# A change to a kernel

A Trainium2 kernel in raw Bass. Each change is traced through the code before it is run; then its result is given, and at the end why.

## The inputs

From the reference program:

~~~python
D_MODEL = 1024
BATCH = 1
SEQ = 256
DEPTH = 2
GRID_W = 64
CTX_LEN = 256
N_MIXERS = 2
N_POOL_LAYERS = (DEPTH + 1) // 2
N_DELTA_LAYERS = DEPTH // 2
NORM_EPS = 1e-6
POOL_WINDOWS = (2, 4, 8, 16)
N_POOL_GROUPS = 4
POOL_GROUP = D_MODEL // N_POOL_GROUPS
DN_HEADS = 8
DN_HEAD_DIM = D_MODEL // DN_HEADS
DN_CONV = 5
DN_CHUNK = 64
PEER_HEADS = 8
PEER_KEY_DIM = 256
PEER_N_KEYS = 128
PEER_N_EXPERTS = PEER_N_KEYS ** 2
PEER_TOPK = 16
PEER_BLOCK = 128
kernel_name = "hybrid_pool_deltanet_peer_dit"
_drawn_inputs = setup_inputs
def setup_inputs(seed: int = 0) -> dict:
    key = jax.random.key(seed)
    ks = jax.random.split(key, 24)
    D = D_MODEL
    f32 = jnp.float32
    nrm = lambda k, shape, s: jax.random.normal(k, shape, f32) * s
    dt = jnp.exp(jax.random.uniform(ks[13], (N_DELTA_LAYERS, 2, DN_HEADS), f32,
                                    minval=float(np.log(1e-3)), maxval=float(np.log(1e-1))))
    return {
        "x": nrm(ks[0], (BATCH, SEQ, D), 1.0),
        "c": nrm(ks[1], (BATCH, D), 1.0),
        "ctx": nrm(ks[2], (BATCH, CTX_LEN, D), 1.0),
        "c_ctx": nrm(ks[3], (D,), 1.0),
        "mod_w": nrm(ks[4], (DEPTH, D, 6 * D), 0.5 * D ** -0.5),
        "mod_b": nrm(ks[5], (DEPTH, 6 * D), 0.02),
        "norm1_g": 1.0 + nrm(ks[6], (DEPTH, D), 0.02),
        "norm2_g": 1.0 + nrm(ks[7], (DEPTH, D), 0.02),
        "pool_w": nrm(ks[8], (N_POOL_LAYERS, N_POOL_GROUPS, POOL_GROUP, POOL_GROUP), POOL_GROUP ** -0.5),
        "pool_scale": 1.0 + nrm(ks[9], (N_POOL_LAYERS, D), 0.1),
        "dn_w_in": nrm(ks[10], (N_DELTA_LAYERS, D, 4 * D + 4 * DN_HEADS), D ** -0.5),
        "dn_conv_w": nrm(ks[11], (N_DELTA_LAYERS, DN_CONV, 3 * D), DN_CONV ** -0.5),
        "dn_a_log": jnp.log(jax.random.uniform(ks[12], (N_DELTA_LAYERS, 2, DN_HEADS), f32, minval=1.0, maxval=16.0)),
        "dn_dt_bias": dt + jnp.log(-jnp.expm1(-dt)),
        "dn_norm_g": 1.0 + nrm(ks[14], (N_DELTA_LAYERS, DN_HEAD_DIM), 0.02),
        "dn_w_out": nrm(ks[15], (N_DELTA_LAYERS, D, D), D ** -0.5),
        "peer_wq": nrm(ks[16], (DEPTH, D, PEER_HEADS * PEER_KEY_DIM), D ** -0.5),
        "peer_keys": nrm(ks[17], (DEPTH, PEER_HEADS, 2, PEER_N_KEYS, PEER_KEY_DIM // 2), (PEER_KEY_DIM // 2) ** -0.5),
        "peer_u": nrm(ks[18], (DEPTH, PEER_N_EXPERTS, D), D ** -0.5),
        "peer_v": nrm(ks[19], (DEPTH, PEER_N_EXPERTS, D), 0.5),
        "final_g": 1.0 + nrm(ks[20], (D,), 0.02),
    }
def setup_inputs(seed=0):
    import zlib
    import numpy as np
    out = dict(_drawn_inputs(seed))
    spreads = {}
    factors = {'ctx': 3.055,
     'c_ctx': 4.378,
     'norm1_g': 4.146,
     'norm2_g': 3.287,
     'dn_norm_g': 8.0,
     'final_g': 2.952}
    for name, (base, spread) in spreads.items():
        noise = np.random.default_rng([zlib.crc32(name.encode()), seed]).standard_normal(out[name].shape)
        drawn = base * np.exp(spread * noise) if base else spread * noise
        out[name] = __import__('jax').numpy.asarray(drawn.astype(out[name].dtype))
    for name, factor in factors.items():
        out[name] = (out[name] * factor).astype(out[name].dtype)
    return out
~~~

## The kernel

This version passes the check below. Parts that the changes do not touch are left out, as marked.

~~~python
from contextlib import ExitStack
import numpy as np
import concourse.bass as bass
import concourse.mybir as mybir
F32 = mybir.dt.float32
F32R = mybir.dt.float32r
BF16 = mybir.dt.bfloat16
U32 = mybir.dt.uint32
I32 = mybir.dt.int32
ACT = mybir.ActivationFunctionType
ALU = mybir.AluOpType
AX = mybir.AxisListType
P = 128
D = 1024
NC = D // P
T = 256
DEPTH = 2
# ... lines 18 to 21 left out
HEADS = 8
TOPK = 16
NKEYS = 128
NT = T // P
NQ = 2 * HEADS
NE = NKEYS
NMOD = 6 * NC
MOD_RING = 8
GRP = 512
# ... lines 31 to 37 stand in the diff
AHEAD = 2
# ... lines 39 to 56 left out
NORM_PICK = (96, 22)
# ... lines 58 to 67 stand in the diff
    return 38 + KV_STEP * j
def build(nc, a, out):
    ctx = ExitStack()
    with ctx:
        def sb(name, shape, dt=F32):
            return ctx.enter_context(nc.sbuf_tensor(name, shape, dt))
        def sem(name):
            return ctx.enter_context(nc.semaphore(name))
# ... lines 76 to 80 left out
        h_hi = sb("h_hi", [P, NC, T], F32R)
        h_lo = sb("h_lo", [P, NC, T], F32R)
        hi_all, lo_all = (sb(x, [P, RING, NC, P], F32R) for x in ("hi", "lo"))
        hi, lo = ([x[:, i] for i in range(RING)] for x in (hi_all, lo_all))
        mods = sb("mods", [P, DEPTH, NMOD, 2])
        ident = sb("ident", [P, P])
        iota = sb("iota", [P, NCAND])
        cols = sb("cols", [P, 5])
        eps, one, eps_q, inv_d, w_q = (cols[:, i:i + 1] for i in range(5))
# ... lines 90 to 93 left out
        mark = sb("mark", [P, 16])
# ... lines 95 to 98 left out
        flat = buf[:, :, :].rearrange("p b t -> p (b t)")
        def region(block, shape, dt=F32):
            n = int(np.prod(shape))
            if dt == BF16:
                n //= 2
            v = flat[:, block * T:block * T + n]
            if dt != F32:
                v = v.bitcast(dt)
            names = "abc"[:len(shape)]
            if len(shape) > 1:
                v = v.rearrange(f"p ({' '.join(names)}) -> p {' '.join(names)}",
                                **{c: s for c, s in zip(names[1:], shape[1:])})
            return v
# ... lines 112 to 118 left out
        res = [region(0, (NC, T)), region(116, (NC, T))]
        sq = region(84, (NC, T))
        hn = region(92, (NC, T))
        nrm = region(100, (NC, T))
# ... lines 123 to 134 left out
        norm_sq = [sq, sq, x_pool, region(16, (NC, T))]
# ... lines 136 to 138 left out
        norm_std = [std, std, region(31, (T,)), region(29, (T,))]
# ... lines 140 to 146 stand in the diff
                names = "abcd"[:len(shape)]
# ... lines 148 to 150 left out
        cw = in_g4(40, 5, 3 * HEADS)
        w_ab = in_g4(160, NC, 4 * HEADS)
        ab_c = in_g4(416, 3, 4 * HEADS)
        glog = in_g4(512, 4, 4 * HEADS)
# ... lines 155 to 158 left out
        CH = P // 2
        NV = 2 * HEADS
        state = [at(29696 + 1024 * d, HEADS, P) for d in range(2)]
# ... lines 162 to 196 left out
        c_WT = lo_f[:, 1024:3072].rearrange("p (c d h i) -> p c d h i", c=2, d=2, h=HEADS)
        c_UM = at(2048, 2, HEADS, P)
        c_KG = at(20480, 2, HEADS, P)
# ... lines 200 to 224 left out
        ytok = region(16, (NT, D))
        sq_c = hn_c = region(16, (NC, T))
# ... lines 227 to 232 left out
        late_tiles = [region(b, (D,)) for b in (64, 68, 72, 76, 88, 124)]
        late_sums = region(110, (MOD_TILES[1],))
        c_late = region(112, (D,))
# ... lines 236 to 238 left out
        pY = ctx.enter_context(nc.psum_tensor("pY", [P, 4, 512], F32))
        pS_pair = ctx.enter_context(nc.psum_tensor("pS", [P, 2, 512], F32))
        pG_pair = ctx.enter_context(nc.psum_tensor("pG", [P, 2, 512], F32))
        pS = [pS_pair[:, i] for i in range(2)]
        pG = [pG_pair[:, i] for i in range(2)]
# ... lines 244 to 258 stand in the diff
        q_weight = w_q[:, :].to_broadcast([P, P])
# ... lines 260 to 263 left out
        evacuated = sem("evacuated")
# ... lines 265 to 281 left out
        mod_in = [sem(f"mod_in{i}") for i in range(MOD_RING)]
# ... lines 283 to 290 left out
        mod_tile_used = sem("mod_tile_used")
        dve = sem("dve")
        squares = sem("squares")
        squares_folded = sem("squares_folded")
        squares_summed = sem("squares_summed")
        mean_sq = sem("mean_sq")
        std_ready = sem("std_ready")
        normed = sem("normed")
        pool_mm = sem("pool_mm")
        res_ready = sem("res_ready")
        h_split = sem("h_split")
        h_hi_ready = sem("h_hi_ready")
# ... lines 303 to 308 left out
        fin_ready = sem("fin_ready")
        y_tok = sem("y_tok")
        y_chan = sem("y_chan")
# ... lines 312 to 325 left out
        c_up = pS_pair[:, :, :].rearrange("p a b -> p (a b)")
# ... lines 327 to 334 left out
        c_late_up = sem("c_late_up")
        ab_mm = sem("ab_mm")
        tap_first = sem("tap_first")
# ... lines 338 to 368 left out
        kg = sem("kg")
# ... lines 370 to 372 left out
        e_sb = sem("e_sb")
# ... lines 374 to 376 left out
        u_mm = sem("u_mm")
        u_sb = sem("u_sb")
        ws_mm = sem("ws_mm")
        vn = sem("vn")
        ds_mm = sem("ds_mm")
        s_upd = sem("s_upd")
# ... lines 383 to 389 left out
        o_scaled = sem("o_scaled")
# ... lines 391 to 396 stand in the diff
        K2 = KD + NKV + NIN + NC
        E2 = 2 * NQ
# ... lines 399 to 403 left out
            def loop(self, i, per):
                self.base, self.i, self.per, self.start = self.n, i, per, self.n
            def end(self, trips):
                assert self.n - self.base == self.per, (self.n - self.base, self.per)
                self.n, self.base = self.base + self.per * trips, None
            def link(self, ins):
                self.mark(ins)
                self.wait()
            def mark(self, ins):
                self.n += 1
                ins.then_inc(self.s, 1)
            def wait_but_one(self):
                self.eng.wait_ge(self.s, (self.n if self.base is None else self.i * self.per + self.n) - 1)
            def wait(self):
                self.eng.wait_ge(self.s, self.n if self.base is None else self.i * self.per + self.n)
        @block.sync
        def _(sp):
# ... lines 421 to 441 left out
            def stream(k0, d0, n_blocks):
                with sp.Fori(0, n_blocks // RING) as n:
                    for j in range(RING):
# ... lines 445 to 456 stand in the diff
            def stream_conv():
# ... lines 458 to 470 stand in the diff
                loads += [(q_pick(j - RING - AHEAD) + 2, 1, j) for j in range(RING + AHEAD, NQ + RING)]
                loads += [(X_ADDS[3] + 1, 1, j) for j in range(AHEAD, RING + AHEAD)]
# ... lines 473 to 479 left out
                        sp.dma_start(mod_tile, a["mod_tiles"][k]).then_inc(mod_tile_in, 16)
# ... lines 481 to 495 left out
        def _(act):
            s = nc.scalar
            tables = [0]
            def preload(func):
                s.activation(table[:, tables[0] % 10:tables[0] % 10 + 1], eps[:, :], func)
                tables[0] += 1
            act.wait_ge(ready, 3)
            act.wait_ge(cvec_in, 16)
# ... lines 504 to 511 stand in the diff
                if k == 1 or k > 3:
                    act.wait_ge(normed, (1, None, None, k, k, k, 8)[k - 1])
                s.activation(norm_std[k] if k < 4 else std_c if k == 4 else std, norm_bank(k), ACT.Sqrt,
                             bias=eps[:, :]).then_inc(std_ready, 1)
            def split_hi(n, k0, j):
                k = RING * n + (k0 + j) if n is not None else k0 + j
                slot = (k0 + j) % RING
                rounds = (k0 + j) // RING + 1
                act.wait_ge(raw_in[slot], (n + rounds) * 16 if n is not None else 16 * rounds)
                act.wait_ge(block_done, k + 1)
                s.copy(hi[slot][:, :, :], raw[slot][:, :, :]).then_inc(hi_ready, 1)
            def h_high(src, q):
                s.copy(h_hi[:, 4 * q:4 * q + 4, :], src[:, 4 * q:4 * q + 4, :]).then_inc(h_hi_ready, 1)
            def context_step(i):
# ... lines 526 to 572 left out
                for b in range(2):
# ... lines 574 to 579 left out
                    for q in range(2):
# ... lines 581 to 585 left out
                        if i == UW[b] + q + 6:
                            act.wait_ge(u_mm, 2 * b + q + 1)
# ... lines 588 to 593 stand in the diff
                        for d in range(2):
                            ins = s.copy(state[d][:, 4 * q:4 * q + 4, :], scan_bank(q, d).rearrange("p (h i) -> p h i", h=4))
# ... lines 596 to 772 left out
            def early_z(j):
                act.wait_ge(block_done, KZ + j + 1 + RING)
                s.copy(zs[:, j:j + 1, :], pS[j % 2][:, 0:T].unsqueeze(1)).then_inc(evacuated, 1)
            def cond_row():
# ... lines 777 to 791 stand in the diff
                act.wait_ge(gl_e, 4)
                s.activation(gtmp[:, 2:4], gtmp[:, 2:4], ACT.Ln, bias=one[:, :]).then_inc(gl_e, 1)
# ... lines 794 to 807 stand in the diff
                if b % 2 == 0:
# ... lines 809 to 899 left out
        def _(ve):
# ... lines 901 to 956 left out
            def norm(k, x, layer, sub, which):
                ve.wait_ge(std_ready, k + 1)
                link(v.reciprocal(inv_std, std))
                link(v.tensor_tensor(hn, x, inv_std.unsqueeze(1).to_broadcast([P, NC, T]), ALU.mult))
                for c in range(NC):
                    ins = v.tensor_scalar(nrm[:, c, :], hn[:, c, :], mods[:, layer, (3 * sub + 1) * NC + c, which:which + 1],
                                          mods[:, layer, 3 * sub * NC + c, which:which + 1], ALU.mult, ALU.add)
                ins.then_inc(normed, 1)
            def add_branch(x, ps_of, layer, sec, which, signal, c0=0, c1=NC):
                for c in range(c0, c1):
# ... lines 967 to 974 stand in the diff
                return pY[:, c // 2, (c % 2) * T:(c % 2) * T + T]
# ... lines 976 to 1059 left out
            def decay(f, part):
                t = slice(2 * f, 2 * f + 2)
# ... lines 1062 to 1070 stand in the diff
                    link(v.tensor_scalar(gl, gl, 0.0, None, ALU.max))
                    v.memset(mark[:, 8:9], 0.0).then_inc(gl_x, 1)
                else:
                    ve.wait_ge(gl_e, 3 + 2 * f)
                    link(v.tensor_tensor(gl, gl, gx, ALU.add))
                    link(v.tensor_tensor(gl, gl, rows(2), ALU.mult))
                    link(v.tensor_scalar(gl, gl, -1.0, None, ALU.mult))
                    log_beta = gl.rearrange("p t (d k h) -> p t d k h", d=2, k=2)[:, :, :, 1]
                    v.tensor_copy(lb_b[:, t, 0], log_beta[:, :, 0])
                    for k in range(2):
                        ins = v.tensor_copy(lb_b[:, 2 * f + k, 1], log_beta[:, 1 - k, 1])
                    link(ins)
                    v.memset(mark[:, 5:6], 0.0).then_inc(gl_done, 1)
# ... lines 1084 to 1094 left out
            def context_step(i):
# ... lines 1096 to 1153 left out
                for b in range(2):
# ... lines 1155 to 1175 left out
                    if i == UW[b] - 1:
                        ve.wait_ge(ex_ready, b + 1)
                        ve.wait_ge(beta_in, 1)
                        for gi, (d, q) in enumerate(GROUPS):
                            g = HEADS * d + 4 * q
                            ve.wait_ge(e_mm, 20 * b + 16 + gi + 1)
# ... lines 1182 to 1187 stand in the diff
                    context_update(0, 1, 0)
# ... lines 1189 to 1194 left out
            def context_vn(b, st):
# ... lines 1196 to 1202 stand in the diff
                    cc, _ = half(st, d)
# ... lines 1204 to 1210 stand in the diff
                u0, n0 = NT * HEADS * g, NPICK * g
# ... lines 1212 to 1214 left out
                def pick_step(u, i, u0=u0):
# ... lines 1216 to 1220 left out
                    elif i == 1:
                        for lo_, hi_, nb in RECTS:
                            o = cand[:, OFF[lo_]:OFF[lo_] + (hi_ - lo_) * nb].rearrange("p (a b) -> p a b", b=nb)
                            ins = v.scalar_tensor_tensor(o, top[2][:, u, lo_:hi_].unsqueeze(2).to_broadcast([P, hi_ - lo_, nb]), float(NKEYS),
# ... lines 1225 to 1324 left out
            def h_low(k, src):
                for q in range(2):
                    c = slice(4 * q, 4 * q + 4)
                    ve.wait_ge(h_hi_ready, 2 * k + q + 1)
                    v.tensor_tensor(h_lo[:, c, :], src[:, c, :], h_hi[:, c, :].bitcast(F32), ALU.subtract).then_inc(h_split, 4)
# ... lines 1330 to 1336 left out
            def late_mod(k, row):
                buf = k % len(late_tiles)
# ... lines 1339 to 1387 stand in the diff
            ve.wait_ge(mod_ready, 6)
            scale = mods[:, 1, 4 * NC:5 * NC, 0]
# ... lines 1390 to 1595 left out
            for f in range(2):
                ve.wait_ge(h_hi_ready, 2 * 5 + f + 1)
                for c in range(4 * f, 4 * f + 4):
                    v.scalar_tensor_tensor(h_lo[:, c, :], nrm[:, c, :], mods[:, 1, 3 * NC + c, 0:1], h_hi[:, c, :].bitcast(F32),
# ... lines 1600 to 1606 stand in the diff
            ve.wait_ge(fin_ready, 7)
# ... lines 1608 to 1614 left out
        def _(pool):
# ... lines 1616 to 1628 left out
            def context_step(i):
# ... lines 1630 to 1638 left out
                for b in range(2):
# ... lines 1640 to 1646 left out
                    for d in range(2):
                        if i == (PREP + 37, SCAN[0] + 16)[b] + 3 * d:
# ... lines 1649 to 1652 left out
                            ins = g_.tensor_tensor(c_KG[:, d], c_KT[:, BODIES[b][1][d]], ex[:, b, d, 1].unsqueeze(2).to_broadcast([P, HEADS, P]), ALU.mult)
                            if d:
                                ins.then_inc(kg, 1)
            def gather_rows(g, table):
                for i in range(NPICK):
# ... lines 1658 to 1664 left out
                    g_.indirect_dma_start(rows_uv[n % ROW_RING].rearrange("p a d -> p (a d)"), None, table,
                                          bass.IndirectOffsetOnAxis(expert[:, i:i + 1].bitcast(U32), 0)).then_inc(row_in[n % ROW_RING], 16)
            keys_of(0, 1)
# ... lines 1668 to 1676 stand in the diff
                    for j in range(RING):
# ... lines 1678 to 1708 left out
        def _(pe):
# ... lines 1710 to 1727 left out
            def to_channels(*groups):
                for m in groups:
# ... lines 1730 to 1732 left out
                    for q in range(GRP // P):
                        t_.matmul(pG[0][:, 8 * m + 2 * q:8 * m + 2 * q + 2], row[m % 2][:, q * P:(q + 1) * P], both_parts,
                                  start=True, stop=True, skip_group_check=True).then_inc(mods_T, 1)
            def norm(k):
# ... lines 1737 to 1743 stand in the diff
                for r in range(NT):
# ... lines 1745 to 1796 left out
            def s_block(n, k0, e0, j, out, banks, split=None):
                slot = (k0 + j) % RING
                pe.wait_ge(lo_ready, RING * n + (k0 + j + 1 + RING) if n is not None else k0 + j + 1 + RING)
                pe.wait_ge(evacuated, RING * n + (e0 + j + 3 - banks) if n is not None else e0 + j + 3 - banks)
                for c in range(NC):
                    if split is not None:
                        pe.wait_ge(h_split, NC * split + c + 1)
                    t_.matmul(out, hi[slot][:, c, :], h_hi[:, c, :], start=(c == 0), stop=False)
                    t_.matmul(out, hi[slot][:, c, :], h_lo[:, c, :], start=False, stop=False)
                    mm = t_.matmul(out, lo[slot][:, c, :], h_hi[:, c, :], start=False, stop=(c == NC - 1))
                mm.then_inc(block_done, 1)
                return mm
            def conv_blocks(k, e, nb):
                with pe.Fori(0, nb // RING) as n:
                    for j in range(RING):
                        s_block(n, k, e, j, pY[:, j, 0:T], RING)
            def s_blocks(k, e, nb):
# ... lines 1814 to 1836 stand in the diff
                for r in range(NT):
# ... lines 1838 to 1876 left out
                for b in range(2):
# ... lines 1878 to 1899 left out
                    for lv in range(5):
                        if i == LEVELS[b] + LEVEL_STEP * lv:
                            if lv == 0:
# ... lines 1903 to 1908 stand in the diff
                                    pe.wait_ge(e_sb, 16 * b + 4 * (lv - 1) + gi + 1)
                                for hh in range(4):
                                    for r in HALVES:
                                        mm = mm1(c_banks[gi][r, CH * hh:CH * hh + CH], c_BE[b][r, g + hh, :], c_EE[r, g + hh, 1, :])
                                mm.then_inc(rp, 1)
                        if i == LEVELS[b] + LEVEL_STEP * lv + 2:
# ... lines 1915 to 1920 stand in the diff
                                        mm = mm1(c_banks[gi][r, T + CH * hh:T + CH * hh + CH], *((e, x) if lv < 4 else (x, e)))
                                mm.then_inc(e_mm, 1)
                    for q in range(2):
# ... lines 1924 to 1931 left out
                        if i == UW[b] + q + 4:
                            pe.wait_ge(wt_sb, 2 * b + q + 1)
                            for d in range(2):
                                for hh in range(4):
                                    for st in range(2):
# ... lines 1937 to 1942 stand in the diff
                if i == SCAN[0] + 3:
# ... lines 1944 to 1950 left out
            def context_ws(b, st):
                pe.wait_ge(u_sb, 2 * b + 2)
                pe.wait_ge(wt_sb, 2 * b + 2)
                pe.wait_ge(s_upd, 4 * b + 2 * st + 1)
                for q in range(2):
# ... lines 1956 to 1973 stand in the diff
                if q:
                    pe.wait_ge(fin_ready, 1)
# ... lines 1976 to 1979 left out
            def sparse_peer(g, k0, e0, split):
# ... lines 1981 to 2017 left out
                for i in range(NPICK):
# ... lines 2019 to 2060 left out
                    if g < 2 and i == NORM_PICK[g]:
                        pe.wait_ge(scores_read, HEADS * (g + 1))
                        pe.wait_ge(res_ready, 6)
                        norm(3 + g)
# ... lines 2065 to 2079 stand in the diff
                for i in range(2, 4):
                    for h in range(HEADS):
                        mm = t_.matmul(pG[1][:, P + HEADS * i + h:P + HEADS * i + h + 1], k_sq[1][:, h, (i % 2) * P:(i % 2 + 1) * P], inv_d[:, :],
# ... lines 2083 to 2091 stand in the diff
            for j in range(AHEAD):
# ... lines 2093 to 2294 left out
            pe.wait_ge(squares_summed, 1)
# ... lines 2296 to 2302 stand in the diff
def blocks_of(m):
# ... lines 2304 to 2318 left out
    for lv in range(1, 6):
# ... lines 2320 to 2337 left out
    bias = np.stack([x["dn_dt_bias"][0], np.zeros((2, HEADS), np.float32)], 1).reshape(-1)
# ... lines 2339 to 2350 left out
        "mod_tiles": f(np.concatenate([x["mod_w"][0][:, MOD_TILE0 * P:], x["mod_w"][1]], 1).T.reshape(-1, P, NC, P).transpose(0, 1, 3, 2).reshape(-1, P, D)),
# ... lines 2352 to 2370 left out
~~~

## The check

Each version is built for the chip and then run in the instruction-level simulator with its race detector on. The run must end, and the outputs must be finite and agree with the reference within bounds. A version can fail by a data race, a semaphore race, a deadlock, NaN or inf, wrong values, a read of memory that it has not written, or a refusal by the build. The simulator fills memory that was never written with NaN and refuses most reads of bytes that still belong to an earlier tile. The race detector takes semaphore waits and drains, with what follows from them, as order. Queue order serves between TensorE's matmuls and transposes, except in the row-tile case below; on another engine it does not order a compute instruction's write after an earlier compute instruction's read, whatever the distance. It also counts as data races, when nothing orders them, two engines on one PSUM bank and 32-partition quadrant, reads included; two matmuls from different row tiles of one tiling mode into one bank and quadrant; and two Pool instructions in which different Q7 cores both read or both write the same 16 partitions, the cores being counted from each operand's start partition. A wait on an engine's compute instruction covers its earlier compute instructions. Most reads of SBUF or PSUM bytes last written under another tensor's name are refused, padding included.

## Change 1, to the kernel above

~~~diff
--- before.py
+++ after.py
@@ -31,7 +31,6 @@
 N_GRP = 6 * D // GRP
 FRONT_GRP = 10
 MOD_TILES = (26, 30)
-MOD_TRIP = 3
 MOD_TILE0 = 5 * NC
 NIN = 4 * NC
 RING = 4
@@ -58,10 +57,12 @@
 KV_STEP = 5
 PREP = 133
 LEVEL_STEP = 6
-LEVELS = (157, 210)
-UW = (187, 240)
-SCAN = (196, 249)
-GAP_TILES = 12
+LEVELS = (157, 212)
+UW = (187, 241)
+SCAN = (196, 250)
+GAP_TILES = 4
+PAIR_TILES = (0, 3) + (2,) * 9 + (5,)
+X_HALF = {"turn": 207, "add": (210, 211), "square": 213, "mean": 217, "root": 219, "inverse": 221, "scale": 222, "shift": (233, 234), "high": 249, "low": 253}
 def q_pick(j):
     return TOPK * (HEADS - 1 + j // 2) + 22 + 4 * (j % 2)
 def kv_pick(j):
@@ -140,7 +141,11 @@
         conv_x = region(8, (3 * HEADS, T))
         zs = region(32, (HEADS, T))
         conv_k, conv_v = region(96, (HEADS, T)), region(116, (HEADS, T))
-        sq_x = region(32, (NC, T))
+        HALF = [slice(0, P), slice(P, T)]
+        xh_sq = [region(96, (NC, P)), region(32, (NC, P))]
+        xh_hat = [region(100, (NC, P)), region(36, (NC, P))]
+        xh_norm = [region(96, (NC, P)), region(40, (NC, P))]
+        xh_std = [flat[:, 29536:29536 + P], region(44, (P,))]
         def in_g4(off, *shape):
             v = g4_all[:, off:off + int(np.prod(shape))]
             if len(shape) > 1:
@@ -244,15 +249,21 @@
         banks = [pS[0], pS[1], pG[0], pG[1]]
         c_banks = [pY[:, 0], pY[:, 1], pG[0], pG[1]]
         def norm_bank(k):
-            return (pG[1] if k < 2 else pY[:, 3] if k < 5 else pS[1] if k == 5 else pG[0])[:, 0:T]
+            return (pG[1] if k < 2 else pY[:, 3] if k < 5 else pG[0])[:, 0:T]
+        def x_turned(r, c):
+            return (pS[c // 4] if r else pY[:, c // 4])[:, P * (c % 4):P * (c % 4) + P]
+        x_mean_bank = [pG[1][:, T:T + P], pY[:, 3, 0:P]]
+        ab_bank = [pY[:, 2, 0:4 * HEADS], pG[1][:, 96:96 + 4 * HEADS]]
         def by_head(bank):
             return bank.rearrange("p (h i) -> p h i", h=HEADS)
         def four(bank):
             return bank[:, 0:T].rearrange("p (h i) -> p h i", h=4)
         def level_out(gi):
             return c_banks[gi][:, T:2 * T].rearrange("p (h i) -> p h i", h=4)
-        def scan_bank(q, d):
-            return c_banks[2 * (1 - q) + d]
+        def scan_bank(q, d, last=False):
+            return pG[d] if last else c_banks[2 * (1 - q) + d]
+        def ws_bank(q, last=False):
+            return pG[q] if last else c_banks[q]
         def context_conv(j):
             return (conv_k if j < HEADS else conv_v)[:, j % HEADS]
         ones_mean = inv_d[:, :].to_broadcast([P, P])
@@ -391,6 +402,13 @@
         o_T = sem("o_T")
         o_norm = sem("o_norm")
         y_res = sem("y_res")
+        x_chan = sem("x_chan")
+        x_res = sem("x_res")
+        x_sq = sem("x_sq")
+        x_mean = sem("x_mean")
+        x_std = sem("x_std")
+        x_normed = sem("x_normed")
+        x_hi = sem("x_hi")
         block = ctx.enter_context(nc.Block())
         KD = 2 * L0
         NKV = 2 * HEADS
@@ -445,12 +463,10 @@
                         sp.wait_ge(lo_ready, RING * n + (k0 + j + 1))
                         sp.dma_start(raw[j][:, :, :], a["blocks"][bass.ds(RING * n + (d0 + j), 1)]
                                      .rearrange("o p c e -> p (o c) e")).then_inc(raw_in[j], 16)
-            def late_mods(trip):
-                for j in range(MOD_TRIP):
-                    k = MOD_TRIP * trip + j
-                    if k >= len(late_tiles):
-                        sp.wait_ge(mod_tile_used, MOD_TILES[0] + k - len(late_tiles) + 1)
-                    sp.dma_start(late_tiles[k % len(late_tiles)], a["mod_tiles"][MOD_TILES[0] + k]).then_inc(mod_in[k % len(late_tiles)], 16)
+            def late_tile(k):
+                if k >= len(late_tiles):
+                    sp.wait_ge(mod_tile_used, MOD_TILES[0] + k - len(late_tiles) + 1)
+                sp.dma_start(late_tiles[k % len(late_tiles)], a["mod_tiles"][MOD_TILES[0] + k]).then_inc(mod_in[k % len(late_tiles)], 16)
             def conv_block(b):
                 sp.wait_ge(lo_ready, KD + b + 1)
                 sp.dma_start(raw[b % RING][:, :, :], a["blocks"][W_IN + HEADS + b if b < NKV else W_IN + b - NKV]).then_inc(raw_in[b % RING], 16)
@@ -458,13 +474,15 @@
                 for b in range(RING, NKV + RING):
                     conv_block(b)
                 sp.wait_ge(row_used, 2 * NPICK)
-                for trip in range(GAP_TILES // MOD_TRIP):
-                    late_mods(trip)
-                for trip in range(3 * HEADS // RING):
-                    if trip:
-                        for j in range(RING):
-                            conv_block(NKV + RING * trip + j)
-                    late_mods(GAP_TILES // MOD_TRIP + trip)
+                used_at = [0, 0, 1, 2] + [2 * p + 3 for p, n in enumerate(PAIR_TILES) for _ in range(n)]
+                ring = len(late_tiles)
+                loads = [(used_at[k - ring] if k >= ring else -RING, 0, k) for k in range(MOD_TILES[1])]
+                loads += [(b - RING - 1, 1, b) for b in range(RING, 3 * HEADS)]
+                for _, kind, k in sorted(loads):
+                    if kind:
+                        conv_block(NKV + k)
+                    else:
+                        late_tile(k)
             def peer_stream():
                 sp.wait_ge(scores_done, HEADS)
                 loads = [(3 * TOPK + TOPK * (n // 2) + 6 + 5 * (n % 2), 0, n) for n in range(MOD_TILES[0])]
@@ -504,8 +522,8 @@
             s.activation(small[:, 128:128 + 2 * NC], c_vec, ACT.Silu).then_inc(silu_done, 1)
             def norm(k, x, wait):
                 wait()
-                s.activation(norm_sq[k] if k < 4 else sq_c if k == 4 else sq_x if k == 5 else sq, x, ACT.Square).then_inc(squares, 1)
-                if k not in (2, 3, 4, 5):
+                s.activation(norm_sq[k] if k < 4 else sq_c if k == 4 else sq, x, ACT.Square).then_inc(squares, 1)
+                if k not in (2, 3, 4):
                     norm_root(k)
             def norm_root(k):
                 act.wait_ge(mean_sq, k + 1)
@@ -588,6 +606,22 @@
                             for st in range(2):
                                 ins = s.copy(c_UM[:, st, 4 * q:4 * q + 4, :], c_banks[2 * q + st].rearrange("p (h t) -> p h t", h=4))
                             ins.then_inc(u_sb, 1)
+                if i == X_HALF["square"]:
+                    act.wait_ge(x_res, 1)
+                    s.activation(xh_sq[0], res[0][:, :, HALF[0]], ACT.Square).then_inc(x_sq, 1)
+                if i == X_HALF["root"]:
+                    act.wait_ge(x_mean, 1)
+                    s.activation(xh_std[0], x_mean_bank[0], ACT.Sqrt, bias=eps[:, :]).then_inc(x_std, 1)
+                    preload(ACT.Gelu)
+                if i == X_HALF["high"]:
+                    act.wait_ge(u_mm, 4)
+                    act.wait_ge(kg, 2)
+                    act.wait_ge(x_normed, 1)
+                    s.copy(h_hi[:, :, HALF[0]], xh_norm[0]).then_inc(x_hi, 1)
+                for j in range(AHEAD):
+                    if i == X_HALF["high"] + 2 + j:
+                        act.wait_ge(u_mm, 4)
+                        split_hi(None, KD + NKV, j)
                 if i == SCAN[0] + 2:
                     for q in range(2):
                         act.wait_ge(ds_mm, q + 1)
@@ -777,15 +811,24 @@
                 act.wait_ge(c_late_in, 16)
                 act.wait_ge(std_ready, 6)
                 s.copy(c_up, c_late).then_inc(c_late_up, 1)
-            for j in range(AHEAD):
-                split_hi(None, KD + NKV, j)
-            norm(5, res[0], lambda: act.wait_ge(fin_ready, 3))
-            norm_root(5)
+            def x_square(f):
+                c = slice(4 * f, 4 * f + 4)
+                return s.activation(xh_sq[1][:, c], res[0][:, c, HALF[1]], ACT.Square)
+            def x_high(f):
+                c = slice(4 * f, 4 * f + 4)
+                s.copy(h_hi[:, c, HALF[1]], xh_norm[1][:, c]).then_inc(h_hi_ready, 1)
+            preload(ACT.Sqrt)
+            act.wait_ge(x_res, 2)
+            x_square(0).then_inc(x_sq, 1)
+            act.wait_ge(fin_ready, 3)
+            x_square(1).then_inc(squares, 1)
+            act.wait_ge(mean_sq, 6)
+            s.activation(xh_std[1], x_mean_bank[1], ACT.Sqrt, bias=eps[:, :]).then_inc(std_ready, 1)
+            act.wait_ge(x_normed, 2)
+            x_high(0)
+            act.wait_ge(normed, 6)
+            x_high(1)
             cond_row()
-            act.wait_ge(kg, 2)
-            act.wait_ge(normed, 6)
-            for q in range(2):
-                h_high(nrm, q)
             def decay_logs():
                 act.wait_ge(gl_x, 2)
                 s.activation(gtmp[:, 2:4], gtmp[:, 2:4], ACT.Exp).then_inc(gl_e, 1)
@@ -794,14 +837,15 @@
             def key_squares():
                 act.wait_ge(silu_c, NKV // RING + 2 * HEADS // RING)
                 s.activation(k_sq[1], conv_x[:, HEADS:2 * HEADS], ACT.Square).then_inc(l2_sq, 1)
-            conv_blocks(KD + NKV, E2 + NKV, 0, conv_x, 3 * HEADS, (decay_logs, lambda: None), key_squares)
+            conv_blocks(KD + NKV, E2 + NKV, 0, conv_x, 3 * HEADS, (lambda: act.wait_ge(ds_mm, 8), decay_logs), key_squares)
             for j in range(AHEAD):
                 split_hi(None, KZ, j + AHEAD)
-                early_z(j)
             act.wait_ge(l2_mm, 2)
             act.wait_ge(gl_done, 2)
             s.activation(logs[:, 2:4], pG[1][:, P + 16:P + 32].rearrange("p (a h) -> p a h", a=2), ACT.Ln, bias=eps[:, :], scale=float(D)).then_inc(logs_in, 1)
             preload(ACT.Exp)
+            for j in range(AHEAD):
+                early_z(j)
             act.wait_ge(tabs_built, 2)
             s.activation(beta[:, 2:4], lb_b[:, 2:4], ACT.Exp).then_inc(beta_in, 1)
             def prepare(b, ph):
@@ -967,8 +1011,24 @@
                     i = v.scalar_tensor_tensor(x[:, c, :], ps_of(c), mods[:, layer, sec * NC + c, which:which + 1],
                                                x[:, c, :], ALU.mult, ALU.add)
                 i.then_inc(signal, 1)
-            def y_moved(c):
-                return (pS[0], pS[1], pY[:, 2], pY[:, 3])[c // 2][:, (c % 2) * T:(c % 2) * T + T]
+            def x_residual(r, f):
+                for c in range(4 * f, 4 * f + 4):
+                    x = res[0][:, c, HALF[r]]
+                    ins = v.scalar_tensor_tensor(x, x_turned(r, c), mods[:, 0, 5 * NC + c, 0:1], x, ALU.mult, ALU.add)
+                return ins
+            def x_inverse(r):
+                link(v.reciprocal(xh_std[r], xh_std[r]))
+            def x_scale(r):
+                link(v.tensor_tensor(xh_hat[r], res[0][:, :, HALF[r]], xh_std[r].unsqueeze(1).to_broadcast([P, NC, P]), ALU.mult))
+            def x_shift(r, f):
+                for c in range(4 * f, 4 * f + 4):
+                    ins = v.tensor_scalar(xh_norm[r][:, c], xh_hat[r][:, c], mods[:, 1, NC + c, 0:1], mods[:, 1, c, 0:1], ALU.mult, ALU.add)
+                return ins
+            def x_low(r, c, signal, n):
+                v.tensor_tensor(h_lo[:, c, HALF[r]], xh_norm[r][:, c], h_hi[:, c, HALF[r]].bitcast(F32), ALU.subtract).then_inc(signal, n)
+            def x_logs(r):
+                ve.wait_ge(ab_mm, 2 + r)
+                link(v.tensor_tensor(glog[:, 2 + r], ab_bank[r], ab_c[:, 0], ALU.mult))
             def y_half(c):
                 return pS[c // 2 % 2][:, (c % 2) * T:(c % 2) * T + T]
             def y_chunk(c):
@@ -1062,9 +1122,12 @@
                 gl, gx = glog[:, t], gtmp[:, t]
                 rows = lambda i: ab_c[:, i:i + 1, :].to_broadcast([P, 2, 4 * HEADS])
                 if part == 0:
-                    ve.wait_ge(ab_mm, f + 1)
-                    ab = (pG[1][:, 64:128] if f else pY[:, 3, 0:64]).rearrange("p (a b) -> p a b", a=2)
-                    link(v.tensor_tensor(gl, ab, rows(0), ALU.mult))
+                    if f == 0:
+                        ve.wait_ge(ab_mm, 1)
+                        ab = pY[:, 3, 0:64].rearrange("p (a b) -> p a b", a=2)
+                        link(v.tensor_tensor(gl, ab, rows(0), ALU.mult))
+                    else:
+                        x_logs(1)
                     link(v.tensor_tensor(gl, gl, rows(1), ALU.add))
                     ch.mark(v.scalar_tensor_tensor(gx, gl, -1.0, gl, ALU.mult, ALU.min))
                     ch.wait()
@@ -1182,6 +1245,24 @@
                             per_row = lambda x: x[:, 4 * q:4 * q + 4].unsqueeze(2).to_broadcast([P, 4, CH])
                             v.tensor_tensor(c_X[:, g:g + 4, :], level_out(gi), per_row(ex[:, b, d, 0]), ALU.mult)
                             v.tensor_tensor(c_BE[b][:, g:g + 4, :], level_out(gi), per_row(beta[:, b, d]), ALU.mult).then_inc(ew, 1)
+                for f in range(2):
+                    if i == X_HALF["add"][f]:
+                        ve.wait_ge(x_chan, 1)
+                        ins = x_residual(0, f)
+                        if f:
+                            ins.then_inc(x_res, 1)
+                    if i == X_HALF["shift"][f]:
+                        ins = x_shift(0, f)
+                        if f:
+                            ins.then_inc(x_normed, 1)
+                if i == X_HALF["inverse"]:
+                    ve.wait_ge(x_std, 1)
+                    x_inverse(0)
+                if i == X_HALF["scale"]:
+                    x_scale(0)
+                if i == X_HALF["low"]:
+                    ve.wait_ge(x_hi, 1)
+                    x_low(0, slice(0, NC), x_hi, 1)
                 if i == SCAN[0] + 5:
                     context_vn(0, 1)
                 if i == SCAN[0] + 8:
@@ -1196,7 +1277,7 @@
                 for q in range(2):
                     ve.wait_ge(ws_mm, 4 * b + 2 * st + q + 1)
                     x = c_UM[:, st, 4 * q:4 * q + 4, :]
-                    v.tensor_tensor(x, x, c_banks[q].rearrange("p (h t) -> p h t", h=4), ALU.subtract).then_inc(vn, 3 if b + q == 0 else 1)
+                    v.tensor_tensor(x, x, ws_bank(q, b + st == 2).rearrange("p (h t) -> p h t", h=4), ALU.subtract).then_inc(vn, 3 if b + q == 0 else 1)
             def context_update(b, st, q):
                 ve.wait_ge(ds_mm, 4 * b + 2 * st + q + 1)
                 for d in range(2):
@@ -1204,7 +1285,7 @@
                     for hh in range(4):
                         h = 4 * q + hh
                         ins = v.scalar_tensor_tensor(state[d][:, h, :], state[d][:, h, :], ex[:, b, d, 2 + cc, h:h + 1],
-                                                     scan_bank(q, d)[:, P * hh:P * hh + P], ALU.mult, ALU.add)
+                                                     scan_bank(q, d, b + st == 2)[:, P * hh:P * hh + P], ALU.mult, ALU.add)
                 ins.then_inc(s_upd, 1)
             def sparse_peer(g, k0, after=None):
                 val, pos = top[0], top[1]
@@ -1339,49 +1420,54 @@
                 ve.wait_ge(mod_in[buf], 16 * (front_rounds + k // len(late_tiles) + 1))
                 v.scalar_tensor_tensor(late_tiles[buf], row, 1.0, late_tiles[buf], ALU.mult, ALU.mult,
                                        accum_out=late_sums[:, k:k + 1]).then_inc(mod_tile_used, 1)
+            for f in range(2):
+                ve.wait_ge(x_chan, 2 + f)
+                x_residual(1, f).then_inc(fin_ready if f else x_res, 1)
             context_update(1, 0, 1)
+            x_logs(0)
+            ve.wait_ge(std_ready, 6)
+            x_inverse(1)
+            x_scale(1)
+            for f in range(2):
+                x_shift(1, f).then_inc(normed if f else x_normed, 1)
+            for f in range(2):
+                ve.wait_ge(h_hi_ready, 2 * 3 + f + 1)
+                x_low(1, slice(4 * f, 4 * f + 4), h_split, 4)
             context_vn(1, 1)
-            ve.wait_ge(y_chan, 3)
-            add_branch(res[0], y_moved, 0, 5, 0, fin_ready)
-            for q in range(2):
-                context_update(1, 1, q)
             ve.wait_ge(c_late_in, 16)
-            late_mod(0, c_late)
-            norm(5, res[0], 1, 0, 0)
-            for k in range(1, 5):
+            for k in range(GAP_TILES - 1):
                 late_mod(k, c_late)
-            h_low(3, nrm)
-            decay(1, 0)
-            for k in range(5, GAP_TILES):
-                late_mod(k, c_late)
-            def conv_section(c0, w0, dst, nb):
-                with ve.Fori(0, nb // (2 * RING)) as n:
-                    ch.loop(n, 2 * RING * 3)
-                    for p in range(RING):
-                        for i in (0, 1, 3, 4):
-                            for j in (2 * p, 2 * p + 1):
-                                if i == 0:
-                                    ve.wait_ge(tap_first, 2 * RING * n + (c0 + j + 1))
-                                elif i == 4 and j % 2:
-                                    ch.wait()
-                                else:
-                                    ch.wait_but_one()
-                                t0, t1 = max(0, 2 - i), min(T, T + 2 - i)
-                                o = dst[:, bass.ds(2 * RING * n + j, 1), t0:t1].rearrange("p o t -> p (o t)")
-                                ins = v.scalar_tensor_tensor(o, pY[:, j % RING, t0 + i - 2:t1 + i - 2], cw[:, i, bass.ds(2 * RING * n + (w0 + j), 1)],
-                                                             o, ALU.mult, ALU.add)
-                                if i < 4:
-                                    ch.mark(ins)
-                                else:
-                                    ins.then_inc(evacuated, 1)
-                        for k in ((0, 1), (2,), (3, 4), (5,))[p]:
-                            ve.wait_ge(c_late_up, 1)
-                            ve.wait_ge(mod_in[k], 16 * n + 16 * (front_rounds + GAP_TILES // (2 * MOD_TRIP) + 1))
-                            v.scalar_tensor_tensor(late_tiles[k], c_up, 1.0, late_tiles[k], ALU.mult, ALU.mult,
-                                                   accum_out=late_sums[:, bass.ds(2 * MOD_TRIP * n + (GAP_TILES + k), 1)]).then_inc(mod_tile_used, 1)
-                    ch.end(nb // (2 * RING))
-            conv_section(NKV, 0, conv_x, 3 * HEADS)
-            decay(1, 1)
+            context_update(1, 1, 0)
+            late_mod(GAP_TILES - 1, c_late)
+            def taps(p):
+                for i in (0, 1, 3, 4):
+                    for j in (2 * p, 2 * p + 1):
+                        if i == 0:
+                            ve.wait_ge(tap_first, NKV + j + 1)
+                        elif i == 4 and j % 2:
+                            ch.wait()
+                        else:
+                            ch.wait_but_one()
+                        t0, t1 = max(0, 2 - i), min(T, T + 2 - i)
+                        o = conv_x[:, j, t0:t1]
+                        ins = v.scalar_tensor_tensor(o, pY[:, j % RING, t0 + i - 2:t1 + i - 2], cw[:, i, j:j + 1], o, ALU.mult, ALU.add)
+                        if i < 4:
+                            ch.mark(ins)
+                        else:
+                            ins.then_inc(evacuated, 1)
+            k = GAP_TILES
+            for p in range(3 * HEADS // 2):
+                taps(p)
+                if p == 0:
+                    context_update(1, 1, 1)
+                if p == 1:
+                    decay(1, 0)
+                    ve.wait_ge(c_late_up, 1)
+                if p == 3 * HEADS // 2 - 1:
+                    decay(1, 1)
+                for _ in range(PAIR_TILES[p]):
+                    late_mod(k, c_up)
+                    k += 1
             ve.wait_ge(mod_tile_used, sum(MOD_TILES))
             m0 = NMOD - MOD_TILES[1]
             v.tensor_tensor(mods[:, 1, m0:NMOD, 0], late_sums, small[:, NMOD + m0:2 * NMOD], ALU.add).then_inc(mod_ready, 1)
@@ -1600,7 +1686,7 @@
                                            ALU.add, ALU.subtract).then_inc(h_split, 1)
             sparse_peer(2, K2)
             for q in range(4):
-                ve.wait_ge(y_chan, 4 + q)
+                ve.wait_ge(y_chan, 3 + q)
                 for c in (2 * q, 2 * q + 1):
                     i = v.scalar_tensor_tensor(res[0][:, c, :], y_chunk(c), mods[:, 1, 5 * NC + c, 0:1], res[0][:, c, :], ALU.mult, ALU.add)
                 i.then_inc(fin_ready, 1)
@@ -1668,9 +1754,10 @@
             gather_rows(0, a["experts0"])
             gather_rows(1, a["experts0"])
             pool.dma_start(c_late, a["c_row"][0:1, :].to_broadcast([P, D])).then_inc(c_late_in, 16)
-            pool.wait_ge(ws_mm, 8)
             for j in range(AHEAD):
                 pool.wait_ge(hi_ready, KD + NKV + j + 1)
+                if j:
+                    pool.wait_ge(ws_mm, 8)
                 g_.tensor_tensor(lo[j][:, :, :], raw[j][:, :, :], hi[j][:, :, :].bitcast(F32), ALU.subtract).then_inc(lo_ready, 1)
             def lo_blocks(k, nb):
                 with pool.Fori(0, nb // RING) as n:
@@ -1737,7 +1824,7 @@
                 pe.wait_ge(squares, k + 1)
                 pe.wait_ge(std_ready, k)
                 for c in range(NC):
-                    mm = t_.matmul(norm_bank(k), ones_mean, (norm_sq[k] if k < 4 else sq_c if k == 4 else sq_x if k == 5 else sq)[:, c, :],
+                    mm = t_.matmul(norm_bank(k), ones_mean, (norm_sq[k] if k < 4 else sq_c if k == 4 else sq)[:, c, :],
                                    start=(c == 0), stop=(c == NC - 1))
                 mm.then_inc(mean_sq, 1)
             def pool_project(w):
@@ -1814,23 +1901,29 @@
                 with pe.Fori(0, nb // RING) as n:
                     for j in range(RING):
                         s_block(n, k, e, j, pS[j % 2][:, 0:T], 2)
-            def y_transposed(g):
-                pe.wait_ge(y_tok, 3 * (g + 1))
+            def y_transposed():
+                pe.wait_ge(y_tok, 9)
                 for c in range(NC):
                     for r in range(NT):
-                        bank = (pS[0], pS[1], pY[:, 2], pY[:, 3])[c // 2] if g == 1 else pY[:, c // 2]
-                        mm = t_.transpose(bank[:, (c % 2) * T + r * P:(c % 2) * T + (r + 1) * P],
+                        mm = t_.transpose(pY[:, c // 2, (c % 2) * T + r * P:(c % 2) * T + (r + 1) * P],
                                           ytok[:, r, c * P:(c + 1) * P], ident[:, :])
-                    if g == 2 and c % 2:
+                    if c % 2:
                         mm.then_inc(y_chan, 1)
-                if g < 2:
-                    mm.then_inc(y_chan, 1)
+            def x_transposed(r):
+                for c in range(NC):
+                    mm = t_.transpose(x_turned(r, c), ytok[:, r, c * P:(c + 1) * P], ident[:, :])
+                    if c == NC - 1 or r and c == NC // 2 - 1:
+                        mm.then_inc(x_chan, 1)
+            def x_mean_part(r, f):
+                for c in range(4 * f, 4 * f + 4):
+                    mm = t_.matmul(x_mean_bank[r], ones_mean, xh_sq[r][:, c], start=(c == 0), stop=(c == NC - 1), skip_group_check=True)
+                return mm
             def mm1(o, l, x, start=True, stop=True):
                 return t_.matmul(o, l, x, start=start, stop=stop, skip_group_check=True)
             HALVES = [slice(0, CH), slice(CH, P)]
             def ab_tile(k, r, out):
                 for c in range(NC):
-                    mm = t_.matmul(out, (nrm if k else h_ctx)[:, c, r * P:(r + 1) * P], w_ab[:, c, :],
+                    mm = t_.matmul(out, xh_norm[r][:, c] if k else h_ctx[:, c, r * P:(r + 1) * P], w_ab[:, c, :],
                                    start=(c == 0), stop=(c == NC - 1), skip_group_check=True)
                 return mm
             def context_step(i):
@@ -1903,6 +1996,7 @@
                                 pe.wait_ge(et_sb, 2 * b + 2)
                                 if b:
                                     pe.wait_ge(s_upd, 5)
+                                    pe.wait_ge(x_res, 1)
                             for gi, (d, q) in enumerate(GROUPS):
                                 g = HEADS * d + 4 * q
                                 if lv:
@@ -1915,6 +2009,8 @@
                             for gi, (d, q) in enumerate(GROUPS):
                                 g = HEADS * d + 4 * q
                                 pe.wait_ge(x_ready, 20 * b + 4 * lv + gi + 1)
+                                if b and lv == 1 and gi == 3:
+                                    pe.wait_ge(x_std, 1)
                                 for hh in range(4):
                                     for r in HALVES:
                                         e, x = c_EE[r, g + hh, 0, :], c_X[r, g + hh, :]
@@ -1937,6 +2033,15 @@
                                         _, r = half(st, d)
                                         mm = mm1(c_banks[2 * q + st][r, P * hh:P * hh + P], c_BE[b][r, HEADS * d + 4 * q + hh, :], c_VT[r, tiles[d], 4 * q + hh, :])
                             mm.then_inc(u_mm, 1)
+                if i == X_HALF["turn"]:
+                    pe.wait_ge(s_upd, 5)
+                    pe.wait_ge(y_tok, 4)
+                    x_transposed(0)
+                if i == X_HALF["mean"]:
+                    pe.wait_ge(x_sq, 1)
+                    pe.wait_ge(e_sb, 20)
+                    x_mean_part(0, 0)
+                    x_mean_part(0, 1).then_inc(x_mean, 1)
                 if i == SCAN[0]:
                     pe.wait_ge(u_sb, 2)
                     context_ds(0, 0)
@@ -1956,18 +2061,20 @@
                     for hh in range(4):
                         for d in range(2):
                             cc, r = half(st, d)
-                            mm = mm1(c_banks[q][r, P * hh:P * hh + P], c_WT[:, cc, d, 4 * q + hh, :], state[d][:, 4 * q + hh, :])
+                            mm = mm1(ws_bank(q, b + st == 2)[r, P * hh:P * hh + P], c_WT[:, cc, d, 4 * q + hh, :], state[d][:, 4 * q + hh, :])
                     mm.then_inc(ws_mm, 3 if b + q == 0 else 1)
-            def context_ds(b, st):
+            def context_ds(b, st, qs=(0, 1)):
                 pe.wait_ge(kg, b + 1)
                 if b or st:
                     pe.wait_ge(vn, 4 * b + 2 * st + 2)
-                for q in range(2):
+                for q in qs:
+                    if b + st == 2 and q:
+                        pe.wait_ge(s_upd, 8)
                     for hh in range(4):
                         for d in range(2):
                             _, r = half(st, d)
                             h = 4 * q + hh
-                            mm = mm1(scan_bank(q, d)[:, P * hh:P * hh + P], c_KG[r, d, h, :], c_UM[r, st, h, :])
+                            mm = mm1(scan_bank(q, d, b + st == 2)[:, P * hh:P * hh + P], c_KG[r, d, h, :], c_UM[r, st, h, :])
                     mm.then_inc(ds_mm, 1)
             def ctx_transposed(q):
                 pe.wait_ge(y_tok, 3)
@@ -2065,15 +2172,14 @@
             sparse_peer(0, 0, 0, 0)
             sparse_peer(1, L0, NQ, 1)
             pe.wait_ge(y_tok, 6)
-            y_transposed(1)
+            x_transposed(1)
+            pe.wait_ge(x_normed, 1)
+            ab_tile(1, 0, ab_bank[0]).then_inc(ab_mm, 1)
+            pe.wait_ge(x_sq, 2)
+            x_mean_part(1, 0)
+            pe.wait_ge(squares, 6)
+            x_mean_part(1, 1).then_inc(mean_sq, 1)
             context_ws(1, 1)
-            context_ds(1, 1)
-            norm(5)
-            pe.wait_ge(normed, 6)
-            for r in range(NT):
-                mm = ab_tile(1, r, pG[1][:, 64 + 32 * r:96 + 32 * r])
-            mm.then_inc(ab_mm, 1)
-            pe.wait_ge(s_upd, 9)
             def key_sums():
                 pe.wait_ge(l2_sq, 2)
                 pe.wait_ge(gl_x, 2)
@@ -2083,9 +2189,15 @@
                                        start=True, stop=True, skip_group_check=True)
                 mm.then_inc(l2_mm, 1)
             pe.wait_ge(h_split, NC * 4)
-            conv_blocks(KD + NKV, E2 + NKV, 3 * HEADS - RING)
+            for j in range(RING):
+                s_block(None, KD + NKV, E2 + NKV, j, pY[:, j, 0:T], RING)
+                if j in (0, 2):
+                    context_ds(1, 1, (j // 2,))
+            pe.wait_ge(normed, 6)
+            pe.wait_ge(s_upd, 9)
+            ab_tile(1, 1, ab_bank[1]).then_inc(ab_mm, 1)
+            conv_blocks(KD + NKV + RING, E2 + NKV + RING, 3 * HEADS - RING)
             key_sums()
-            conv_blocks(KD + NKV + 3 * HEADS - RING, E2 + NKV + 3 * HEADS - RING, RING)
             def early_z(j):
                 s_block(None, KD + NKV + 3 * HEADS, E2 + NKV + 3 * HEADS, j, pS[j % 2][:, 0:T], 2)
             pe.wait_ge(mod_tile_used, sum(MOD_TILES))
@@ -2296,7 +2408,7 @@
             square_sum(6 + NC - 1, 0)
             square_sum(6 + NC, NC - 1).then_inc(mean_sq, 1)
             sparse_peer(2, K2, E3, 5)
-            y_transposed(2)
+            y_transposed()
             for c in range(NC):
                 mm = square_sum(6 + NC + c // 2 + 1, c)
             mm.then_inc(mean_sq, 1)
~~~

### Trace

1. Hunks in order.
- Constants: `LEVELS[1]` 212, `UW[1]` 241, `SCAN[1]` 250, `GAP_TILES` 4, new `PAIR_TILES`, `X_HALF`.
- Regions `xh_sq`, `xh_hat`, `xh_norm`, `xh_std` replace `sq_x`.
- Banks: `x_turned`, `x_mean_bank`, `ab_bank`; the last scan step moves to `pG`.
- Seven `x_*` semaphores.
- SP: sorted `late_tile` and `conv_block` loads.
- ACT: norm 5 split by token half; two `split_hi` moved into `context_step`; hooks and `early_z` moved.
- DVE: `x_*` helpers, `decay`, unrolled `taps`, `y_chan` wait.
- Pool: `ws_mm` wait only for j=1.
- PE: `x_transposed`, `x_mean_part`, new waits, `context_ds` split by q, four unrolled `s_block`.

2. Tile counts. `PAIR_TILES` has 12 entries summing to 0+3+18+5 = 26; plus 4 gives 30 = `MOD_TILES[1]`. `used_at` has 30 entries. Loads of blocks 4 to 23 number 20, as before. The counts agree.

3. Semaphore totals.
- `x_chan`: 1 for r=0; 2 and 3 for r=1 (`c == 7 or (r and c == 3)`); DVE waits 1, 2, 3.
- `x_res`, `x_sq`, `x_normed`: each 1 in the context step and 2 afterwards, matching the waits.
- `squares`, `mean_sq`, `std_ready`, `normed`, `fin_ready` each keep one increment in place of the removed norm 5.
- `h_split` gains 4+4, `h_hi_ready` 2, as from `h_low(3)` and `h_high`.
- `y_chan` loses the g=1 increment, and the wait drops from `4 + q` to `3 + q`.
- `ab_mm`: 2 and 3, waited by `x_logs` as `2 + r`.
- `x_hi`: ACT gives 1, DVE waits 1, then adds 1. The second increment follows the wait.
No wait can be met by two different increments.

4. Half 0, steps 207 to 219. `x_turned(0, c)` lies in `pY[:, 0]` and `pY[:, 1]`, which are `c_banks[0]` and `c_banks[1]`. With `vn` and `ws_mm` starting at 3, `s_upd` 5 is the value `context_ws(1, 0)` needs, so body 0's updates are done; PE waits for it. The level-0 matmuls at 212 reuse those banks after `pe.wait_ge(x_res, 1)`. Does preparation of body 1 use these banks around 207? Those lines are left out.
The mean goes to `pG[1][:, 256:384]` at 217. Level 0's second phase (214) wrote there. `e_sb` for b=1, lv=1 is waited as 16+gi+1, so 20 covers the evacuation of group 3. ACT's root at 219 reads the bank while PE at 218 (lv=1, gi=3) writes `c_banks[3][r, 0:256]`, the same bank. Are they ordered? The mean is issued at 217, and the 218 matmul into gi=3 waits only `e_sb` 16+0+3+1 = 20. ACT's Sqrt waits only `x_mean` 1. The added `pe.wait_ge(x_std, 1)` stands in the phase `LEVELS[b] + 6*lv + 2` = 220, not 218.

5. Checking step 4 against order inside a step. PE sequence: step 217 `x_mean_part` raises `x_mean`; step 218 writes groups 0, 1, 2, then 3 and raises `rp`. ACT at step 219 runs the Sqrt after the earlier part of its `context_step`. If ACT at step 218 or 219 first waits on `rp` for lv=1 including gi=3, the Sqrt is ordered after those writes. `x_ready` and `e_sb` producers sit in omitted lines, so it cannot be read who consumes `rp`. If DVE consumes it, reading `pG[1][:, 0:256]`, then both PE-versus-ACT and DVE-versus-ACT meet on one bank and all four quadrants. The Trainium skill, "PSUM — Partial Sum Buffer", states that different columns of one bank and quadrant still collide, reads included. On the printed lines no wait separates the 218 write from the Sqrt; the question stays open on the omitted part.

6. SBUF places. Blocks are 256 floats; (NC, P) is 4 blocks. `xh_sq[0]` and `xh_norm[0]` take 96 to 99, `xh_hat[0]` 100 to 103, all inside `conv_k` (96 to 103). `xh_std[0]` is flat 29536 to 29663, below `conv_v` and `state` at 29696. ACT writes `xh_sq[0]` at 213 after `x_res` 1, which follows `x_chan`, `s_upd` 5. Who last reads `conv_k` is not printed. The shift at 233 overwrites `xh_sq[0]` after DVE's `x_std` wait, which follows `x_mean`; closed. The scale reads `res[0]` after the `link` in `x_inverse`, which covers the residual adds.

7. `h_hi` and `hi` as scratch. ACT's copy at 249 waits `u_mm` 4, `kg` 2, `x_normed` 1. Body 1's u matmuls issue at 241+q+4 = 245, 246. The splits at 251 and 252 carry `u_mm` 4. `x_low(0)` writes `h_lo` at 253 after `x_hi`. `c_WT` is `lo_f[:, 1024:3072]`, which by size is slots 1 and 2 if `lo_f` flattens `lo_all`; slot 0 is then outside, and j=1 keeps `ws_mm` 8. The definition of `lo_f` is omitted.

8. Half 1 and the last scan. DVE order: residuals (reading `pS`), `context_update(1, 0, 1)` (banks pY0, pY1), `x_logs(0)` (pY2), norm, `x_low`, `context_vn(1, 1)`. PE writes `ab_bank[0]` in pY2 and the mean in pY3. With b=1, st=0, q=1 the scan bank is `c_banks[d]`, so pY2 and pY3 are not scan banks. `context_ws(1, 1)` waits `s_upd` 7, then writes `pG`. The four `s_block` into pY follow `h_split` 32, raised after `x_logs(0)` and after `std_ready` 6: closed. `context_ds(q=0)` waits `vn` 8; q=1 waits `s_upd` 8; `ab_tile(1, 1)` into pG1 waits `s_upd` 9. In `context_ds`, d=0 and d=1 row tiles go to different banks. `key_sums` waits `gl_x` 2, after `x_logs(1)`.

9. Deadlock in the conv phase? DVE needs tiles 0 to 2, update q=0, tile 3, taps(0), update q=1. PE: block 0, ds q0, blocks 1 and 2, ds q1, block 3. The `ds_mm` 8 hook on ACT depends on blocks 0 to 2, hence on `lo_ready` and `hi_ready` for block 2; where the hook falls in ACT's `conv_blocks` is omitted. taps(0) needs `tap_first` for blocks 0 and 1, and ds q1 needs only `s_upd` 8, given before taps(0). `decay(1, 0)` at p=1 needs `ab_mm` 3, after block 3 and `s_upd` 9. SP: tile 6 waits for tile 0's use (key 0), tile 10 for tile 4 (key 3, after pair 1); block b has key b−5 and needs only earlier splits. Block 23 has key 18; tile 29 waits for tile 23, used after pair 10. No cycle appears.

10. `c_up` is both `pS` banks. `cond_row` waits `std_ready` 6, which follows `fin_ready` 3, so DVE's `pS` reads are done; readers wait `c_late_up`. `decay(1, 1)` needs `gl_e` 5 from `decay_logs`, which needs `gl_x` 2 from p=1: satisfied.

11. Same-engine neighbours. `x_shift(0, 0)` at 233 follows the linked scale. `x_low(1)` follows `h_hi_ready`. `x_logs(0)` is linked before `decay` adds to `glog[:, 2:4]`. ACT's Sqrt into `xh_std[1]` has no earlier printed reader. `late_tiles` at block 88 and `late_sums` at 110 avoid the new regions.

12. Weighing. Counts, values and wait cycles close on the printed lines. The riskiest new access is the Sqrt at 219 on `pG[1]`: `e_sb` 20 guards the mean's write and `x_std` 1 guards the 220 write, but the 218 write into the same bank has no printed guard. The other scratch aliases rest on omitted lines too. The forecast is a PSUM bank data race, with a pass the next most likely result if ACT itself waits on `rp` first.

Verdict before the run: it fails with a data race (chance of passing: 45 in 100).

### Result

The version failed with a data race.

~~~text
PsumBankConflict: PSUM bank conflict (core 0): PE WRITE(pG) and the earlier Activation READ(pG) both use PSUM bank 7, partitions 0-31, and nothing orders them: the earlier instruction is Activation instruction #1758 and engine PE is only synchronized with Activation instructions through #1754.
Prior Instruction I-4159 : ACT Activation wait:S[x_mean]>=1 out=[dt.float32@buf_set+29536:[[32768, 128], [1, 128]]] in=[dt.float32@pG_set+768:[[1024, 128], [1, 128]], dt.float32@cols_set:[[5, 128], [1, 1]], 1, 0] func=ActivationFunctionType.Sqrt  update:S[x_std]++1
Current Instruction I-20272 :  PE Matmult wait:S[e_sb]>=20 out=[dt.float32@pG_set+512:[[1024, 64], [1, 64]]] in=[dt.float32@parts_set+7744:[[12288, 64], [1, 64]], dt.float32@parts_set+12032:[[12288, 64], [1, 64]]] start_tensor_calc=True stop_tensor_calc=True tile_size=(64, 64) tile_position=(0, 0) 
~~~

## Trying a fix

Steps 4, 5 and 12 found it. I-20272, carrying `e_sb` 20, is the level-1 write for `gi` 3 at step 218; I-4159 is the Sqrt on the same bank, 7. The `x_std` wait stands one phase late, so it moves to this write.

~~~diff
--- before.py
+++ after.py
@@ -2002,4 +2002,6 @@
                                 if lv:
                                     pe.wait_ge(e_sb, 16 * b + 4 * (lv - 1) + gi + 1)
+                                if b and lv == 1 and gi == 3:
+                                    pe.wait_ge(x_std, 1)
                                 for hh in range(4):
                                     for r in HALVES:
@@ -2010,6 +2012,4 @@
                                 g = HEADS * d + 4 * q
                                 pe.wait_ge(x_ready, 20 * b + 4 * lv + gi + 1)
-                                if b and lv == 1 and gi == 3:
-                                    pe.wait_ge(x_std, 1)
                                 for hh in range(4):
                                     for r in HALVES:
~~~

Every later write of `pG[1]` on PE follows `x_std` 1, the step 220 phase included. A deadlock would need the Sqrt to depend on this matmul, yet the message shows the Sqrt as the earlier one, completed without it. Groups 0 to 2 stay unguarded in other banks. No count or space changes. The remaining risk is a second fault in the scratch aliases or the conv phase, which the first race hid; a pass is more likely. Chance of passing: 72 in 100.

The patched version passed the check.

The run confirms that, with the `x_std` wait at the step-218 write of group 3, the check passes; it was not run on a chip. The patch cures the fault by moving one wait a phase earlier. It gives up any overlap of that group's level-1 matmuls with the Sqrt and keeps the rest of the change. Dropping the wait at step 220 loses nothing, since PE has already passed the same wait. The two hunks were not tested apart.

## Why change 1 failed

The deciding rule comes from the message: two engines on one PSUM bank and quadrant need an order, even where their columns are disjoint. Before the change group 3's level-1 matmuls stood at step 216 and, on the printed lines, no Sqrt read this bank in the middle of body 1's levels, so `e_sb` sufficed for them.

A chip would be harmed when the two overlap in time (not run). The Trainium skill, "PSUM — Partial Sum Buffer", reports a collision error and wrong read data even at disjoint columns.

The trace in hindsight. Step 4 decided it: it named the Sqrt at 219, the 218 write into `pG[1]` behind `e_sb` 20, and the `x_std` wait standing at 220.

Step 9 is false in "tile 10 for tile 4 (key 3, after pair 1)": `used_at[4]` is 2·1+3 = 5, since pair 0 takes no tiles. The verdict is unaffected.

The result settles step 5's doubt: no wait in the left-out lines orders the Sqrt after the 218 write of group 3. The possible DVE-versus-ACT conflict named there was not reported; in the patched version any reader behind that group's `rp` follows `x_std`.

Steps 4 to 7 and 9 rested partly on left-out lines (`conv_k` readers, `lo_f`, hook placement). The patched version shows no fault there in the simulator.

To carry over. When a change borrows a PSUM bank for a read by another engine in the middle of a stepped schedule, list by step number every access to that bank by another engine in the quadrants read, whatever its columns. Check that a wait, or what follows from one, orders the read against each of them. For the accesses that come after the read, a wait that puts them behind the reader, directly or through another engine, must stand before the first one, not before a later one.
